# A change to a kernel

A Trainium2 kernel in raw Bass. Each change is traced through the code before it is run; then its result is given, and at the end why.

## The inputs

From the reference program:

~~~python
D_MODEL = 2048
BATCH = 1
SEQ = 256
DEPTH = 2
N_A_LAYERS = DEPTH // 2
N_B_LAYERS = DEPTH - N_A_LAYERS
RWKV_HEAD = 64
RWKV_HEADS = D_MODEL // RWKV_HEAD
D_DECAY_LORA = max(32, int(round(1.8 * D_MODEL ** 0.5 / 32)) * 32)
D_AAA_LORA = max(32, int(round(1.8 * D_MODEL ** 0.5 / 32)) * 32)
D_GATE_LORA = max(32, int(round(0.6 * D_MODEL ** 0.8 / 32)) * 32)
GN_EPS = 64e-5
MOBA_HEAD_DIM = 128
MOBA_HEADS = D_MODEL // MOBA_HEAD_DIM
MOBA_BLOCK = 256
MOBA_TOPK = 3
MOBA_Q_CHUNK = 32
NEG = -1e30
D_FF = ((8 * D_MODEL // 3 + 255) // 256) * 256
ALPHA = (2 * DEPTH) ** 0.25
BETA = (8 * DEPTH) ** -0.25
LN_EPS = 1e-5
kernel_name = "yoco_rwkv7_moba_deepnorm"
_drawn_inputs = setup_inputs
def setup_inputs(seed: int = 0) -> dict:
    key = jax.random.key(seed)
    ks = iter(jax.random.split(key, 40))
    f32 = jnp.float32
    D, F, H, N = D_MODEL, D_FF, RWKV_HEADS, RWKV_HEAD
    A, Bn = N_A_LAYERS, N_B_LAYERS
    HD = MOBA_HEADS * MOBA_HEAD_DIM
    def dense(shape, fan_in, scale=1.0):
        return jax.random.normal(next(ks), shape, f32) * (scale * fan_in ** -0.5)
    def noise(shape, s):
        return jax.random.normal(next(ks), shape, f32) * s
    ratio = jnp.arange(D, dtype=f32) / (D - 1)
    w0_base = -6.0 + 5.0 * ratio ** 0.85 + 0.5
    return {
        "x": jax.random.normal(next(ks), (BATCH, SEQ, D), f32),
        "a_mix": jax.random.uniform(next(ks), (A, 6, D), f32, 0.1, 0.9),
        "a_w_r": dense((A, D, D), D),
        "a_w_k": dense((A, D, D), D),
        "a_w_v": dense((A, D, D), D),
        "a_w_o": dense((A, D, D), D, BETA),
        "a_w0": w0_base[None, :] + noise((A, D), 0.1),
        "a_w1": dense((A, D, D_DECAY_LORA), D, 0.1),
        "a_w2": dense((A, D_DECAY_LORA, D), D_DECAY_LORA, 0.1),
        "a_a0": noise((A, D), 0.1),
        "a_a1": dense((A, D, D_AAA_LORA), D, 0.1),
        "a_a2": dense((A, D_AAA_LORA, D), D_AAA_LORA, 0.1),
        "a_g1": dense((A, D, D_GATE_LORA), D),
        "a_g2": dense((A, D_GATE_LORA, D), D_GATE_LORA),
        "a_k_k": 0.85 + noise((A, D), 0.02),
        "a_k_a": 1.0 + noise((A, D), 0.02),
        "a_r_k": -0.04 + noise((A, H, N), 0.02),
        "a_lnx_w": 1.0 + noise((A, D), 0.02),
        "a_lnx_b": noise((A, D), 0.02),
        "kv_w_k": dense((D, HD), D),
        "kv_w_v": dense((D, HD), D),
        "b_w_q": dense((Bn, D, HD), D),
        "b_w_o": dense((Bn, HD, D), HD, BETA),
        "ffn_w_gate": dense((DEPTH, D, F), D),
        "ffn_w_up": dense((DEPTH, D, F), D),
        "ffn_w_down": dense((DEPTH, F, D), F, BETA),
        "ln1_w": 1.0 + noise((DEPTH, D), 0.02),
        "ln1_b": noise((DEPTH, D), 0.02),
        "ln2_w": 1.0 + noise((DEPTH, D), 0.02),
        "ln2_b": noise((DEPTH, D), 0.02),
    }
def setup_inputs(seed=0):
    import zlib
    import numpy as np
    out = dict(_drawn_inputs(seed))
    spreads = {}
    factors = {'a_w1': 8.0,
     'a_w2': 8.0,
     'a_a0': 5.771,
     'a_a1': 8.0,
     'a_a2': 8.0,
     'a_k_k': 8.0,
     'a_k_a': 8.0,
     'a_r_k': 7.811,
     'a_lnx_w': 8.0,
     'a_lnx_b': 8.0}
    for name, (base, spread) in spreads.items():
        noise = np.random.default_rng([zlib.crc32(name.encode()), seed]).standard_normal(out[name].shape)
        drawn = base * np.exp(spread * noise) if base else spread * noise
        out[name] = __import__('jax').numpy.asarray(drawn.astype(out[name].dtype))
    for name, factor in factors.items():
        out[name] = (out[name] * factor).astype(out[name].dtype)
    return out
~~~

## The kernel

This version passes the check below. Parts that the changes do not touch are left out, as marked.

~~~python
from contextlib import ExitStack
import numpy as np
import concourse.bass as bass
from concourse import mybir
F32 = mybir.dt.float32
F32R = mybir.dt.float32r
ALU = mybir.AluOpType
ACT = mybir.ActivationFunctionType
AX = mybir.AxisListType
P = 128
D = 2048
T = 256
TT = T // P
KT = D // P
NB = 512
NJ = D // NB
# ... lines 17 to 19 left out
KC = 2
# ... lines 21 to 27 left out
LR = 96
# ... lines 29 to 46 left out
    {"inner1": 4, "outer1": 2, "inner2": 2, "state1": 2, "inner3": 2, "outer3": 2, "inner4": 2, "outer4": 2, "inner5": 2},
)
WHOLE = 4
ZOUT = [(0, ch) for ch in range(WHOLE, 7)] + [(1, ch) for ch in range(7)] + [(0, 7), (1, 7)]
ZMADE = {4: 1, 5: 2, 6: 3, 0: 4, 1: 5, 2: 6, 3: 7, 7: 8}
STEPS = 8
# ... lines 53 to 58 stand in the diff
LN_EPS = 1e-5
GN_EPS = 64e-5
NEG = -1e30
SCALE = float(P) ** -0.5
DECAY = float(np.exp(-0.5))
C_ID, C_TI, C_IND, C_I64, C_LM, C_AR, C_CAP = np.cumsum(
    [0, P, P, 2, CHUNK, LEVELS * CHUNK, 2 * CHUNK]).tolist()
C_END = C_CAP + 3 * P
def constants():
# ... lines 68 to 71 left out
    c[:, C_ID:C_ID + P] = s == t
# ... lines 73 to 98 left out
class Count:
    def __init__(self, sem):
        self.sem, self.base, self.n = sem, 0, 0
    def up(self, ins):
        ins.then_inc(self.sem, 1)
# ... lines 104 to 113 left out
def trunk(nc, x, rows, rwkv_rows, lora, w, consts, ln_rows, y):
    with ExitStack() as ctx:
        def sem(name):
            return ctx.enter_context(nc.semaphore(name))
        def sb(name, shape, dt=F32, stack=ctx):
            return stack.enter_context(nc.sbuf_tensor(name, shape, dt))
# ... lines 120 to 125 left out
        nsmall = sb("nsmall", [P, 48])
# ... lines 127 to 139 left out
        ident = sb("ident", [P, P])
        mixT = sb("mixT", [P, 6 * KT])
        lnT = sb("lnT", [P, 2 * 2 * 2 * KT])
        pad_big = sb("pad_big", [P, 32])
        with ExitStack() as early:
            big = sb("big", [P, 124 * 256], stack=early)
# ... lines 146 to 150 left out
        ps = ctx.enter_context(nc.psum_tensor("ps", [P, 8, NB], F32))
        def carve(base, at, *shape):
            n = int(np.prod(shape))
            v = base[:, at:at + n]
            if len(shape) == 1:
                return v
            names = "abcd"[:len(shape)]
            return v.rearrange(f"p ({' '.join(names)}) -> p {' '.join(names)}", **{q: n for q, n in zip(names[:-1], shape[:-1])})
        KB = 256
        K_ = carve(big, 0, TT, D)
        L_ = carve(big, 16 * KB, TT, D)
        hw = carve(big, 32 * KB, T)
        ha = carve(big, 33 * KB, T)
        hg = carve(big, 34 * KB, 2, T)
        mtmp = carve(big, 36 * KB, 2, KC, T)
        R_ = carve(big, 40 * KB, TT, D)
        KN_ = carve(big, 56 * KB, TT, D)
        A_ = carve(big, 72 * KB, TT, D)
        xT = carve(big, 88 * KB, KT, T + 1)
        V_ = carve(big, 88 * KB, TT, D)
        xxT = carve(big, 104 * KB + KB // 2, KT, T)
        LK = big[:, 16 * KB:96 * KB].rearrange("p (n x) -> p n x", n=2)
        rowsn = carve(big, 121 * KB, P)
        rowsl = carve(big, 122 * KB, P)
        xn = K_
# ... lines 176 to 181 stand in the diff
        def tmp(place, *shape):
            n = int(np.prod(shape))
            p = places[place]
            p[1] += n
            assert p[1] <= p[2], place
            return carve(p[0], p[1] - n, *shape)
        masks = carve(big, 121 * KB, C_CAP - C_TI)
# ... lines 189 to 199 left out
        S = tmp("a2t", 2, 3, CHUNK)
        PC = carve(pad_ring, 0, 3, 2, 4)
        y_sq = carve(big, 32 * KB, TT, 2 * P)
        parb, parw = carve(a2t, 28 * KB, 2, 2 * P), carve(a2t, 30 * KB, 2, 2 * P)
        g2p = [tmp("rec2", 2, 2 * P) for _ in range(3)]
        E = carve(big, 36 * KB, 2, TT, 2 * P)
        BH = (A_, K_)
        rk = carve(big, 32 * KB, NB)
        ntmp = carve(big, 36 * KB, TT, NB)
        zf = carve(big, 104 * KB + KB // 2, WHOLE * KC, T)
        rawf = raw[:].rearrange("p s k n -> p s (k n)").rearrange("p s (k n) -> p s k n", k=FK)
        H = carve(common, 0, TT, D)
        Zn = carve(common, 16 * KB, TT, D)
        hF = carve(a2t, KT * T, KT, T)
        gtmp = carve(common, 32 * KB, TT, NB)
        wb = carve(big, 40 * KB, 2, D)
        wb_last = carve(a2t, 0, 2, D)
        land = carve(big, 88 * KB, PLAIN, KC, NB)
# ... lines 218 to 220 left out
        held_hi = [spare[:, 0], spare[:, 2], done_k[0], carve(held, 32 * KB, KC, NB)]
        held_lo = [spare[:, 1], spare[:, 3], done_k[1], done[:, :, KC * NB:KC * NB + NB]]
        Kn = carve(big, 40 * KB, TT, D)
        Vn = carve(big, 56 * KB, TT, D)
        Qn = carve(big, 72 * KB, TT, D)
        okept = carve(big, 88 * KB, KEPT, 2, T)
        QKT = [carve(big, (100 + 4 * n) * KB, 2, 4 * P) for n in range(2)]
        Sm = [carve(big, (108 + 3 * n) * KB, 2, 3 * P) for n in range(2)]
        PT = [carve(big, (114 + 3 * n) * KB, 2, 3 * P) for n in range(2)]
        cap = carve(big, 120 * KB, 3 * P)
        raw_landed = [sem(f"raw_landed{s}") for s in range(RING)]
# ... lines 232 to 239 stand in the diff
            sem(n) for n in ("lmix_done", "lora1_made", "lora1_copied", "ones_set", "lora2_made", "lora2_copied"))
        mix_done, mixhi_done, act_ready = sem("mix_done"), sem("mixhi_done"), sem("act_ready")
        dve_step = sem("dve_step")
        masks_in, h0_in, wb_in, cap_in = (sem(n) for n in ("masks_in", "h0_in", "wb_in", "cap_in"))
        cum_made, cum_read, decay_done, nat_done = (sem(n) for n in ("cum_made", "cum_read", "decay_done", "nat_done"))
        ix_set, iz_made, iz_set, ixt_made, ixt_set, first_set, moved = (
            sem(n) for n in ("ix_set", "iz_made", "iz_set", "ixt_made", "ixt_set", "first_set", "moved"))
        y_centred, y_squared = sem("y_centred"), sem("y_squared")
        names = ("tr_made arT_set bkT_set g_made g_set av_made av_set uhw_made uhw_set "
                 "post_made s_made s_set y_made y_set")
        lq = [{n: sem(f"lane{s}_{n}") for n in names.split()} for s in range(2)]
        zz_done, idle_set, y_normed, pool_step = (sem(n) for n in ("zz_done", "idle_set", "y_normed", "pool_step"))
        parb_in, parw_in = ([sem(f"{n}{s}") for s in range(2)] for n in ("parb_in", "parw_in"))
        g2_in = [sem(f"g2_in{s}") for s in range(3)]
        bonus_set, last_z = sem("bonus_set"), sem("last_z")
        npar_in, rk_in, sq_asked, sq_done = (sem(n) for n in ("npar_in", "rk_in", "sq_asked", "sq_done"))
        fill_landed = [sem(f"fill_landed{s}") for s in range(RING)]
        fill_used, fill_copied = sem("fill_used"), sem("fill_copied")
        ix_turned, xt_kept = sem("ix_turned"), sem("xt_kept")
        nk_done = sem("nk_done")
        gate_made, gate_kept = sem("gate_made"), sem("gate_kept")
        z_tr, z_tr_done = sem("z_tr"), sem("z_tr_done")
        zt_kept, zhi_done, w_used = sem("zt_kept"), sem("zhi_done"), sem("w_used")
        tile_done = sem("tile_done")
        xhat_done, ln_tr, ln_aff, ln_hi, h_done = (sem(n) for n in ("xhat_done", "ln_tr", "ln_aff", "ln_hi", "h_done"))
        h_tr, hhi_done, hlo_done = (sem(n) for n in ("h_tr", "hhi_done", "hlo_done"))
        qk_tr, qkt_set, s_made, nm_set, p_set, p_normed, pt_made, pt_set, o_made, o_kept, ohi_set, olo_set, s_read = (
            sem(n) for n in ("qk_tr", "qkt_set", "s_made", "nm_set", "p_set", "p_normed", "pt_made", "pt_set", "o_made", "o_kept", "ohi_set", "olo_set", "s_read"))
        y_out = sem("y_out")
        block = ctx.enter_context(nc.Block())
        @block.sync
        def _(sp):
            def chunk(c, s, src):
                if not isinstance(c, int) or c >= RING:
                    sp.wait_ge(split_done, c - (RING - 1))
                sp.dma_start(raw[:, s], src.rearrange("(k p) n -> p k n", p=P)).then_inc(raw_landed[s], 16)
            def stream(c0, mats, kt, col):
                for n, m in enumerate(mats):
# ... lines 278 to 280 left out
            def stream_first(c0, m, done):
                for ch in range(CJ):
                    rows = m[ch * KC * P:(ch + 1) * KC * P, 0:NB]
                    if c0 + ch in LANDED:
                        s = ch % RING
                        sp.wait_ge(raw_landed[s], (c0 // RING + 1) * 16)
                        sp.wait_ge(chunk_used, done)
                        sp.dma_start(land[:, ch - RING], rows.rearrange("(k p) n -> p k n", p=P)).then_inc(raw_landed[s], 16)
                    else:
                        chunk(c0 + ch, ch % RING, rows)
            def stream_next(c0, m, cs):
                for ch in range(CJ):
                    rows = m[ch * KC * P:(ch + 1) * KC * P, cs]
                    if ch < PLAIN:
                        sp.wait_ge(chunk_used, c0 - CJ + ch + 1)
                        sp.wait_ge(raw_landed[ch], ((c0 + ch) // RING) * 16)
                        sp.dma_start(raw[:, ch], rows.rearrange("(k p) n -> p k n", p=P)).then_inc(raw_landed[ch], 16)
                    else:
                        chunk(c0 + ch, ch % RING, rows)
            def blocks(c0, mats, kt, n, n0=0):
                per = len(mats) * kt // KC
                if per % RING:
                    with sp.Fori(0, n // 2) as i:
                        for b in range(2):
                            for j in range(kt // KC):
                                c = b * (kt // KC) + j
                                chunk(i * (2 * per) + (c0 + c), c % RING,
                                      mats[0][j * KC * P:(j + 1) * KC * P, bass.ds(i * (2 * NB) + (n0 + b) * NB, NB)])
                else:
                    with sp.Fori(0, n) as i:
                        stream(i * per + c0, mats, kt, bass.ds(i * NB + n0 * NB, NB))
# ... lines 312 to 319 stand in the diff
            blocks(PH["proj"][0] + NJ * CJ, [w["r"]], KT, NJ)
            blocks(PH["proj"][0] + 2 * NJ * CJ, [w["v"]], KT, SOLID)
            def load_g2(g):
                if g >= 3:
                    sp.wait_ge(gate_made, g - 2)
                sp.dma_start(g2p[g % 3], lora["g2"][:, g * 2 * P:(g + 1) * 2 * P].rearrange("(k p) n -> p k n", p=P)).then_inc(g2_in[g % 3], 16)
            for n in range(LATE * KT // FK):
                if n == RING:
                    sp.wait_ge(chunk_used, PH["wo"][0])
# ... lines 329 to 331 left out
                cs = slice((EARLY + n // (KT // FK)) * 2 * P, (EARLY + n // (KT // FK) + 1) * 2 * P)
                if n < RING:
                    sp.wait_ge(split_done, PH["wo"][0] - RING + n + 1)
                else:
                    sp.wait_ge(fill_used, n - RING + 1)
                sp.dma_start(rawf[:, s], w["v"][ch * FK * P:(ch + 1) * FK * P, cs].rearrange("(k p) n -> p k n", p=P)).then_inc(fill_landed[s], 16)
            for g in range(3, GROUPS):
                load_g2(g)
            for g in range(WHOLE):
                sp.wait_ge(fill_used, LATE * KT // FK - RING + g + 1)
                sp.dma_start(raw[:, g], w["o"][g * KC * P:(g + 1) * KC * P, 0:NB].rearrange("(k p) n -> p k n", p=P)).then_inc(fill_landed[g], 16)
            for e, (b, ch) in enumerate(ZOUT):
                if e < RING:
                    sp.wait_ge(w_used, e + 1)
# ... lines 346 to 348 left out
            stream_next(PH["up0"][0] + CJ, w["up"][0], slice(0, NB))
# ... lines 350 to 352 left out
            stream_next(PH["kvq"][0] + CJ, w["kv_k"], slice(NB, 2 * NB))
            blocks(PH["kvq"][0] + 2 * CJ, [w["kv_k"]], KT, NJ - 2, 2)
            for n, m in enumerate(("kv_v", "q")):
                blocks(PH["kvq"][0] + (n + 1) * NJ * CJ, [w[m]], KT, NJ)
            for e, (b, ch) in enumerate(OUT):
# ... lines 358 to 360 left out
            stream_next(PH["up1"][0] + CJ, w["up"][1], slice(0, NB))
# ... lines 362 to 364 left out
            for t in range(TT):
                for b in range(NJ):
                    cs = slice(b * NB, (b + 1) * NB)
                    sp.wait_ge(h_done, 3 * TT + t * NJ + b + 1)
                    sp.dma_start(yv[:, t, cs], Zn[:, t, cs]).then_inc(y_out, 16)
            sp.wait_ge(y_out, 16 * TT * NJ)
        @block.gpsimd
        def _(pool):
            xv = x[0].rearrange("(t p) d -> p t d", p=P)
            nc.gpsimd.memset(idle[:], 0.0).then_inc(idle_set, 1)
            pool.wait_ge(idle_set, 1)
# ... lines 376 to 388 stand in the diff
                nc.gpsimd.dma_start(dst[LR:LR + 1], lora[bias]).then_inc(wa2_in, 16)
            pool.wait_ge(rows_made, 2)
            nc.gpsimd.dma_start(masks, consts[:, C_TI:C_CAP]).then_inc(masks_in, 16)
            pool.wait_ge(lora1_made, 3)
            nc.gpsimd.dma_start(R_, rwkv_rows[0:2].partition_broadcast(P)).then_inc(npar_in, 16)
            pool.wait_ge(lora2_made, 2 * NJ)
# ... lines 395 to 398 left out
            def load_row(dst, row, g, landed):
                nc.gpsimd.dma_start(dst[:, g % 2], rwkv_rows[row, g * 2 * P:(g + 1) * 2 * P].partition_broadcast(P)).then_inc(landed[g % 2], 16)
# ... lines 401 to 412 left out
            def naturals(g):
                cs = slice(g * 2 * P, (g + 1) * 2 * P)
                Pi, Pn, Pe = E[:, 0], E[:, 1], L_[:, :, cs]
# ... lines 416 to 424 left out
            def bonus(g):
                cs = slice(g * 2 * P, (g + 1) * 2 * P)
# ... lines 427 to 433 left out
            def finish(g):
                yv, vv, gv = (m[:, :, g * 2 * P:(g + 1) * 2 * P] for m in (R_, KN_, L_))
# ... lines 436 to 474 left out
            nc.gpsimd.dma_start(cap, consts[:, C_CAP:C_END]).then_inc(cap_in, 16)
# ... lines 476 to 481 left out
        def _(pe):
            mm, tr = nc.tensor.matmul, nc.tensor.transpose
            def chunk(c, ch, parity, kt, hi, lo):
                s = (ch + (CF * parity if kt == FT else 0)) % RING
                pe.wait_ge(split_done, c + (ch + 1))
                for k2 in range(KC):
                    k = ch * KC + k2
                    for t in range(TT):
                        o, tok = ps[:, 2 * parity + t, :], slice(t * P, (t + 1) * P)
                        mm(o, hi[:, k, tok], whi[:, s, k2, :], start=(k == 0), stop=False)
                        mm(o, hi[:, k, tok], wlo[:, s, k2, :], start=False, stop=False)
                        last = mm(o, lo[:, k, tok], whi[:, s, k2, :], start=False, stop=(k == kt - 1))
                last.then_inc(chunk_used, 1)
            def job(c, u, parity, kt, hi, lo):
                pe.wait_ge(bank_free[parity], u + 1)
                for ch in range(kt // KC):
                    chunk(c, ch, parity, kt, hi, lo)
            def last_job(c, u, kt, hi, lo):
                per = kt // KC
                kept = 2 * RING if c + per == CHUNKS else RING
                pe.wait_ge(bank_free[1], u + 1)
                for ch in range(per - kept):
                    chunk(c, ch, 1, kt, hi, lo)
                for t in range(TT):
                    tok = slice(t * P, (t + 1) * P)
                    for ch in range(per - kept, per):
# ... lines 508 to 511 left out
                        for k2 in range(KC):
                            k = ch * KC + k2
                            mm(ps[:, 2 + t, :], hi[:, k, tok], wh[:, k2, :], start=False, stop=False)
                            mm(ps[:, 2 + t, :], hi[:, k, tok], wl[:, k2, :], start=False, stop=False)
                            last = mm(ps[:, 2 + t, :], lo[:, k, tok], wh[:, k2, :], start=False, stop=(k == kt - 1))
# ... lines 517 to 523 left out
            def first_job(c, u, ready, ready0):
                pe.wait_ge(bank_free[0], u + 1)
                for ch in range(CJ):
                    pe.wait_ge(ready, ready0 + ch + 1)
                    chunk(c, ch, 0, KT, ahi, alo)
            def jobs(c0, j0, n, kt, hi, lo):
                per = kt // KC
# ... lines 531 to 575 stand in the diff
            def at(g, a, h):
                return (4 * g + 2 * a + h) * HD
            def columns(g, a, h):
                return slice(at(g, a, h), at(g, a, h) + HD)
            def decays(g):
                cs = slice(g * 2 * P, (g + 1) * 2 * P)
# ... lines 582 to 584 left out
                mm(ps[:, 4], tri_i, L_[:, :, cs], start=True, stop=True)
                for a in range(2):
                    for t in range(TT):
                        last = mm(ps[:, 6, 4 * a + 2 * t:4 * a + 2 * t + 2], L_[:, t, (2 * g + a) * P:(2 * g + a + 1) * P], ind, start=True, stop=True)
                last.then_inc(cum_made, 1)
            def transposes_of(g):
                for a, q in enumerate(lq):
# ... lines 592 to 595 left out
                    pairs = slice((2 * g + a) * P, (2 * g + a + 1) * P)
                    arT = A_of(a).rearrange("p (n u t c) -> p n t u c", n=2, u=2, t=TT)
                    bkT = B_of(a).rearrange("p (n t c) -> p n t c", n=2, t=TT)
                    for t in range(TT):
                        tr(arT[:, 0, t], KN_[:, t, pairs], ident[:])
                        tr(arT[:, 1, t], R_[:, t, pairs], ident[:])
                    for n in range(2):
                        for t in range(TT):
                            last = tr(bkT[:, n, t], BH[n][:, t, pairs], ident[:])
                    last.then_inc(q["tr_made"], 1)
            def products(g, a):
# ... lines 607 to 609 left out
                for x in range(2):
                    for t in range(TT):
                        for u in range(2):
                            for h in range(2):
                                last = mm(ps[half(u), 4 + 2 * a + h, (x * TT + t) * P:(x * TT + t + 1) * P], BK[half(h), a, x, t, half(u)],
# ... lines 615 to 757 left out
            def out_parts(n):
                for _ in range(n):
                    g, k2, t = part[0] // 4, part[0] // 2 % 2, part[0] % 2
# ... lines 761 to 822 left out
                    values(s + 1)
                if s + 2 < GROUPS:
                    decays(s + 2)
            for n in range(3):
                c, j = n * NJ * CJ, n * NJ
                first_job(c, j // 2, act_ready, n * (KT // KC))
# ... lines 829 to 834 stand in the diff
            for b in range(2):
                pe.wait_ge(bank_free[b], 6)
            transposes_of(0)
            fill(6)
            for a in range(2):
                products(0, a)
# ... lines 841 to 869 left out
            def z_chunk(e):
                b, ch = ZOUT[e]
                if ch == 0:
                    pe.wait_ge(bank_free[b], j // 2 + 1)
                pe.wait_ge(z_tr_done, ZMADE[ch])
                pe.wait_ge(split_done, c + e + 1)
                for k2 in range(KC):
                    k = ch * KC + k2
                    for t in range(TT):
                        o, tok, s = ps[:, 2 * b + t, :], slice(t * P, (t + 1) * P), e % RING
                        mm(o, ahi[:, k, tok], whi[:, s, k2, :], start=(b == 1 and k == 0), stop=False)
                        mm(o, ahi[:, k, tok], wlo[:, s, k2, :], start=False, stop=False)
                        last = mm(o, alo[:, k, tok], whi[:, s, k2, :], start=False, stop=(k == KT - 1))
# ... lines 883 to 888 left out
            def normed_job(n, name):
# ... lines 890 to 909 left out
                pe.wait_ge(bank_free[0], j // 2 + 1)
# ... lines 911 to 921 left out
            def ffn(layer):
                c0, j0 = PH[f"up{layer}"]
                u0 = layer * FB
                def h_transposes(i):
                    pe.wait_ge(bank_free[1], i + (j0 // 2 + 2 - u0))
# ... lines 927 to 938 left out
                pe.wait_ge(bank_free[0], j // 2 + 1)
# ... lines 940 to 952 left out
            def heads_tr(i):
                pe.wait_ge(bank_free[i // 2 % 2], (j + i // 2) // 2 + 2)
# ... lines 955 to 990 left out
            def out_chunk(e):
                b, ch = OUT[e]
                if ch == 0:
                    pe.wait_ge(bank_free[b], PH["ao"][1] // 2 + 1)
                pe.wait_ge(olo_set, ch + 1)
                pe.wait_ge(split_done, PH["ao"][0] + e + 1)
                for k2 in range(KC):
                    k = ch * KC + k2
                    for t in range(TT):
# ... lines 1000 to 1002 left out
                        last = mm(o, alo[:, k, tok], whi[:, s, k2, :], start=False, stop=(k == KT - 1))
                last.then_inc(chunk_used, 1)
            def linear(p, n):
                b, ch = p // 2 + 1, p % 2 * 4 + n
                if ch == 0:
                    pe.wait_ge(bank_free[b % 2], (j + b) // 2 + 1)
# ... lines 1009 to 1040 left out
        def _(act):
            A = nc.scalar.activation
            def split_hi(c, u, n):
                for ch in range(n):
                    s = (c + ch if isinstance(c, int) else ch) % RING
                    act.wait_ge(raw_landed[s], ((c + ch) // RING + 1 if isinstance(c, int) else u + ch // RING + 1) * 16)
                    src = raw[:, s]
                    if isinstance(c, int) and c + ch in LANDED:
                        src = land[:, LANDED[c + ch]]
                        act.wait_ge(chunk_used, c + ch - LANDED[c + ch] - RING)
# ... lines 1051 to 1063 stand in the diff
            act.wait_ge(lora1_made, 1)
            A(hw[0:LR], ps[0:LR, 4, 0:T], ACT.Tanh).then_inc(lora1_copied, 1)
# ... lines 1066 to 1082 stand in the diff
                        split_hi(i * (2 * CJ) + (c0 + b * CJ + RING), i * (2 * CJ // RING) + (c0 + b * CJ + RING) // RING, CJ)
                        act.wait_ge(chunk_used, i * (2 * CJ) + (c0 + (b + 1) * CJ))
                        nc.scalar.copy(dst[:, :, bass.ds(i * (2 * NB) + (col + b * NB), NB)], ps[:, 2 * b:2 * b + 2, :]).then_inc(bank_free[b], 1)
            def decays(g):
                act.wait_ge(cum_made, g + 1)
                act.wait_ge(nk_done, NJ)
# ... lines 1089 to 1091 left out
                A(PC[:, g % 3].rearrange("p l c -> p (l c)"), ps[:, 6, 0:8], ACT.Exp)
                A(E[:, 0], ci, ACT.Exp)
                A(E[:, 1], ci, ACT.Exp, scale=-1.0).then_inc(cum_read, 1)
            def own_decays(g):
                cs = slice(g * 2 * P, (g + 1) * 2 * P)
                A(L_[:, :, cs], L_[:, :, cs], ACT.Exp, scale=DECAY).then_inc(decay_done, 1)
            def evacuate(c0, b, dst):
                act.wait_ge(chunk_used, c0 + (b + 1) * CJ)
                nc.scalar.copy(dst[:, :, b * NB:(b + 1) * NB], ps[:, 2 * (b % 2):2 * (b % 2) + 2, :]).then_inc(bank_free[b % 2], 1)
            def square(n):
                act.wait_ge(sq_asked, n + 1)
                A(ntmp, KN_[:, :, n * NB:(n + 1) * NB], ACT.Square).then_inc(sq_done, 1)
            def project_first(n, dst, squares):
                for b in range(NJ - 1 if n < 2 else SOLID):
# ... lines 1106 to 1114 left out
                    evacuate(n * NJ * CJ, b, dst)
                if n < 2:
                    c = (n * NJ + NJ - 1) * CJ + RING
                    for g in range(CJ):
                        split_hi(c + g, (c + g) // RING, 1)
                        if g:
                            operand_hi(n + 1, g - 1)
                    operand_hi(n + 1, CJ - 1)
                    evacuate(n * NJ * CJ, NJ - 1, dst)
# ... lines 1124 to 1126 left out
            act.wait_ge(bank_free[0], 6)
            act.wait_ge(bank_free[1], 6)
            def turned(g, a):
# ... lines 1130 to 1135 left out
                nc.scalar.copy(BK[:, a], ps[:, 5 + 2 * a].rearrange("p (n t c) -> p n t c", n=2, t=TT)).then_inc(q["bkT_set"], 1)
# ... lines 1137 to 1139 left out
            def value_part(g, a):
                q = lq[a]
                act.wait_ge(q["av_made"], g + 1)
                dst = L_[:, :, (2 * g + a) * P:(2 * g + a + 1) * P].rearrange("p t (h c) -> p h t c", h=2)
                src = ps[:, 5 + 2 * a, 0:2 * P].rearrange("p (h t c) -> p h t c", h=2, t=TT)
                (nc.scalar.copy(dst, src) if a else move(dst, src)).then_inc(q["av_set"], 1)
            def outer(g, l, aside=None):
                act.wait_ge(ixt_made, 5 * g + l)
                if l < 5:
                    nc.scalar.copy(XT[g % 2][:, 0], ps[:, 0, T:2 * T]).then_inc(xt_kept, 1)
# ... lines 1150 to 1153 left out
                else:
                    nc.scalar.copy(XT[g % 2][:, 0], ps[:, 0, T:2 * T])
                    nc.scalar.copy(XT[g % 2][:, 1], ps[:, 2, 0:T]).then_inc(ixt_set, 1)
            def keep(g):
                act.wait_ge(fill_used, (g - EARLY + 1) * (KT // FK))
                nc.scalar.copy(V_[:, :, g * 2 * P:(g + 1) * 2 * P], ps[:, 3, :].rearrange("p (t c) -> p t c", t=TT)).then_inc(fill_copied, 1)
# ... lines 1160 to 1162 left out
            def squares(g):
                act.wait_ge(y_centred, g + 1)
                A(y_sq, R_[:, :, g * 2 * P:(g + 1) * 2 * P], ACT.Square).then_inc(y_squared, 1)
            def solutions(g, a):
# ... lines 1167 to 1169 left out
                (nc.scalar.copy(UHW[:, a], src) if a else move(UHW[:, a], src)).then_inc(q["uhw_set"], 1)
# ... lines 1171 to 1176 left out
            def keep_gate(g):
                act.wait_ge(gate_made, g + 1)
                nc.scalar.copy(L_[:, :, g * 2 * P:(g + 1) * 2 * P], ps[:, 3, :].rearrange("p (t c) -> p t c", t=TT)).then_inc(gate_kept, 1)
            def keep_zt(g, bank):
                act.wait_ge(z_tr, g + 1)
                nc.scalar.copy(zf[:, KC * g:KC * (g + 1)], ps[:, bank, :].rearrange("p (k t) -> p k t", k=KC)).then_inc(zt_kept, 1)
# ... lines 1183 to 1241 left out
            def z_hi(g, src):
# ... lines 1243 to 1245 left out
                nc.scalar.copy(ahi[:, k], src).then_inc(zhi_done, 1)
# ... lines 1247 to 1266 left out
            def norm_affine(n, c0):
# ... lines 1268 to 1281 left out
                nc.scalar.copy(whi[:, PLAIN], raw[:, PLAIN]).then_inc(hi_done, 1)
                affine(1)
            def held_out():
                act.wait_ge(bank_free[0], (PH["down1"][1] + NJ - 2) // 2 + 2)
                for ch in range(CHUNKS - 2 * RING, CHUNKS):
# ... lines 1287 to 1290 left out
                    nc.scalar.copy(whi[:, s] if late else held_hi[ch - CHUNKS + 2 * RING], raw[:, s]).then_inc(hi_done, 1)
            def ffn(layer):
                c0, _ = PH[f"up{layer}"]
                u0 = layer * FB
                def hidden_hi(i, f0):
                    act.wait_ge(h_tr, i + 1)
                    A(hThi[:, f0, :], ps[:, 4:6, :].rearrange("p a (k t) -> p (a k) t", k=2), ACT.Copy).then_inc(hhi_done, 1)
                split_hi(c0 + RING, c0 // RING + 1, CJ)
                act.wait_ge(chunk_used, c0 + CJ)
                A(gtmp, ps[:, 0:2, :], ACT.Silu).then_inc(bank_free[0], 1)
                split_hi(c0 + RING + CJ, c0 // RING + 1 + CJ // RING, CJ)
                act.wait_ge(h_done, (1 if layer == 0 else 3) * TT)
                with act.Fori(0, FB - 1) as i:
# ... lines 1304 to 1308 left out
                    A(gtmp, ps[:, 0:2, :], ACT.Silu).then_inc(bank_free[0], 1)
# ... lines 1310 to 1319 left out
            for b in range(2):
# ... lines 1321 to 1324 left out
                nc.scalar.copy(Kn[:, :, b * NB:(b + 1) * NB], ps[:, 2 * b:2 * b + 2, :]).then_inc(bank_free[b], 1)
# ... lines 1326 to 1328 left out
            def keep_q(b):
                act.wait_ge(chunk_used, q0 + (b + 1) * CJ)
                nc.scalar.copy(Qn[:, :, b * NB:(b + 1) * NB], ps[:, 2 * (b % 2):2 * (b % 2) + 2, :]).then_inc(bank_free[b % 2], 1)
            def probs(i):
                sm, mx = Sm[i % 2], asm[i % 2]
# ... lines 1334 to 1338 left out
            def keep_pt(i):
                act.wait_ge(pt_made, i + 1)
                nc.scalar.copy(PT[i % 2], ps[:, 4:6, 0:3 * P]).then_inc(pt_set, 1)
            def keep_out(i):
                act.wait_ge(o_made, i + 1)
                if i < KEPT:
                    nc.scalar.copy(okept[:, i], ps[:, 6:8, 0:T]).then_inc(o_kept, 1)
                    return
                act.wait_ge(chunk_used, min(PH["ao"][0], PH["ao"][0] - CJ + i + 1))
                nc.scalar.copy(ahi[:, 2 * i:2 * i + 2], ps[:, 6:8, 0:T]).then_inc(ohi_set, 1)
            def hand_over(i):
                act.wait_ge(chunk_used, PH["ao"][0] - CJ + i + 1)
                nc.scalar.copy(ahi[:, 2 * i:2 * i + 2], okept[:, i]).then_inc(ohi_set, 1)
# ... lines 1352 to 1385 left out
        def _(dve):
# ... lines 1387 to 1391 left out
            def rsqrt_seed(dst, src, t):
                I32 = mybir.dt.int32
                then(V.tensor_scalar(t.bitcast(I32), src.bitcast(I32), 1, None, ALU.logical_shift_right))
                then(V.tensor_scalar(dst.bitcast(I32), t.bitcast(I32), -1.0, float(0x5F3759DF), ALU.mult, ALU.add))
            def newton(dst, src, t):
                then(V.tensor_tensor(t, dst, dst, ALU.mult))
                then(V.scalar_tensor_tensor(out=t, in0=t, scalar=-0.5, in1=src, op0=ALU.mult, op1=ALU.mult))
                then(V.scalar_tensor_tensor(out=dst, in0=t, scalar=1.5, in1=dst, op0=ALU.add, op1=ALU.mult))
            def rsqrt(dst, src, t):
                rsqrt_seed(dst, src, t)
                for _ in range(3):
                    newton(dst, src, t)
            def split_lo(c, n, s0=0):
                for ch in range(n):
                    s = (s0 + ch) % RING
                    dve.wait_ge(hi_done, c + (ch + 1))
                    src = land[:, LANDED[c + ch]] if isinstance(c, int) and c + ch in LANDED else raw[:, s]
                    V.tensor_tensor(wlo[:, s], src, whi[:, s].bitcast(F32), ALU.subtract).then_inc(split_done, 1)
# ... lines 1410 to 1429 stand in the diff
                    dve.wait_ge(chunk_used, n * NJ * CJ - CJ + g + 1)
                if n < 2 and (g >= 2 or n):
                    dve.wait_ge(act_ready, n * (KT // KC) + g - 1)
                for k2 in range(KC):
                    k = g * KC + k2
                    ins = mixed(xxT[:, k] if n == 2 else mtmp[:, g % 2, k2], m, k)
                ins.then_inc(mix_done, 1)
            def tail(n, g):
                dve.wait_ge(mixhi_done, n * (KT // KC) + g + 1)
                V.tensor_tensor(alo[:, g * KC:(g + 1) * KC], xxT[:, g * KC:(g + 1) * KC] if n == 2 else mtmp[:, g % 2],
                                ahi[:, g * KC:(g + 1) * KC].bitcast(F32), ALU.subtract).then_inc(act_ready, 1)
            def normalise(n, part):
                cs = slice(n * NB, (n + 1) * NB)
                kn, b_, k_ = (m[:, :, cs] for m in (KN_, A_, K_))
                k_k, k_a = (bcast_row(R_[:, j, cs]) for j in range(2))
                nr = [nsmall[:, 16 * j:16 * (j + 1)] for j in range(3)]
# ... lines 1446 to 1450 left out
                if part == 0:
                    dve.wait_ge(bank_free[n % 2], 2 + n // 2)
# ... lines 1453 to 1455 left out
                elif part == 1:
# ... lines 1457 to 1463 left out
                elif part == 2:
                    then(V.scalar_tensor_tensor(out=ntmp, in0=b_, scalar=1.0, in1=k_a, op0=ALU.subtract, op1=ALU.mult))
# ... lines 1466 to 1469 left out
            def bonus(n):
                cs = slice(n * NB, (n + 1) * NB)
                dve.wait_ge(bank_free[n % 2], 4 + n // 2)
# ... lines 1473 to 1560 left out
            def group_norm(i, part):
# ... lines 1562 to 1572 left out
                elif part == 1:
                    V.tensor_tensor(heads(yv), heads(yv), per_head(gsm[:, 1]), ALU.subtract).then_inc(y_centred, 1)
# ... lines 1575 to 1639 left out
            def z_lo(g, src):
                k = slice(g * KC, (g + 1) * KC)
                dve.wait_ge(zhi_done, ZMADE[g])
                V.tensor_tensor(alo[:, k], src, ahi[:, k].bitcast(F32), ALU.subtract).then_inc(z_tr_done, 1)
# ... lines 1644 to 1671 left out
            def residual(c0, kt, n):
# ... lines 1673 to 1681 left out
                for b in range(NJ):
                    for ch in range(at, ends[b]):
# ... lines 1684 to 1687 left out
                        V.tensor_tensor(wl, raw[:, s], wh.bitcast(F32), ALU.subtract).then_inc(split_done, 1)
# ... lines 1689 to 1695 left out
                    V.scalar_tensor_tensor(out=Zn[:, :, cs], in0=H[:, :, cs], scalar=ALPHA, in1=ps[:, 2 * (b % 2):2 * (b % 2) + 2, :],
                                           op0=ALU.mult, op1=ALU.add).then_inc(bank_free[b % 2], 1)
                    dve.wait_ge(bank_free[b % 2], (c_jobs[n] + b) // 2 + 2)
                    for t in range(TT):
                        V.bn_stats(stats[:, t, b, :], Zn[:, t, cs])
            def last_block(c0, kt, n, t):
# ... lines 1702 to 1713 left out
                else:
                    ins.then_inc(bank_free[1], 1)
                    dve.wait_ge(bank_free[1], (c_jobs[n] + NJ - 1) // 2 + 2)
# ... lines 1717 to 1729 left out
            def centred(t, b):
                cs = slice(b * NB, (b + 1) * NB)
                V.tensor_scalar(Zn[:, t, cs], Zn[:, t, cs], mv[:, t, 0:1], rstd[:, t:t + 1], ALU.subtract, ALU.mult).then_inc(xhat_done, 1)
            def split_act(n, g):
# ... lines 1734 to 1736 left out
                V.tensor_tensor(alo[:, k], hF[:, k], ahi[:, k].bitcast(F32), ALU.subtract).then_inc(ln_hi, 1)
# ... lines 1738 to 1764 left out
            def ffn(layer):
                c0, j0 = PH[f"up{layer}"]
                u0 = layer * FB
                def multiply(c_end, up_seen):
                    dve.wait_ge(bank_free[0], up_seen)
                    dve.wait_ge(chunk_used, c_end)
                    V.tensor_tensor(gtmp, gtmp, ps[:, 2:4, :], ALU.mult).then_inc(bank_free[1], 1)
                def hidden_lo(i, f0):
                    dve.wait_ge(hhi_done, i + 1)
                    V.tensor_tensor(hTlo[:, f0, :], ps[:, 4:6, :].rearrange("p a (k t) -> p (a k) t", k=2),
                                    hThi[:, f0, :].bitcast(F32), ALU.subtract).then_inc(hlo_done, 1)
# ... lines 1776 to 1800 left out
            def maxima(i):
                sm, mx = Sm[i % 2], asm[i % 2][:, 0]
# ... lines 1803 to 1809 left out
                V.tensor_scalar(mx, mx, NEG / SCALE, -SCALE, ALU.max, ALU.mult).then_inc(nm_set, 1)
# ... lines 1811 to 1817 left out
            def out_lo(i):
                dve.wait_ge(ohi_set, i + 1)
                V.tensor_tensor(alo[:, 2 * i:2 * i + 2], okept[:, i] if i < KEPT else ps[:, 6:8, 0:T],
                                ahi[:, 2 * i:2 * i + 2].bitcast(F32), ALU.subtract).then_inc(olo_set, 1)
# ... lines 1822 to 1851 left out
            for t in range(TT):
                last_block(PH["down1"][0], FT, 3, t)
                for b in range(NJ):
                    cs = slice(b * NB, (b + 1) * NB)
                    V.scalar_tensor_tensor(out=Zn[:, t, cs], in0=Zn[:, t, cs], scalar=mv[:, t, 0:1], in1=wb_last[:, 0, cs],
                                           op0=ALU.subtract, op1=ALU.mult).then_inc(xhat_done, 1)
# ... lines 1858 to 1863 left out
def kernel(**inputs):
# ... lines 1865 to 1874 left out
    rows = give("mix_rows", i["a_mix"][0].reshape(6 * KT, P))
    rwkv_rows = give("rwkv_rows", np.stack([i["a_k_k"][0], i["a_k_a"][0], i["a_r_k"][0].reshape(D), i["a_lnx_w"][0], i["a_lnx_b"][0]]))
    lora = {m: give("lora_" + m, i["a_" + m][0]) for m in ("w1", "w2", "a1", "a2", "g1", "g2")}
# ... lines 1878 to 1886 left out
~~~

## The check

Each version is built for the chip and then run in the instruction-level simulator with its race detector on. The run must end, and the outputs must be finite and agree with the reference within bounds. A version can fail by a data race, a semaphore race, a deadlock, NaN or inf, wrong values, a read of memory that it has not written, or a refusal by the build. The simulator fills memory that was never written with NaN and refuses most reads of bytes that still belong to an earlier tile.

## Change 1, to the kernel above

~~~diff
--- before.py
+++ after.py
@@ -53,6 +53,8 @@
 KEPT = 4
 OUT = [(0, ch) for ch in range(6)] + [(1, ch) for ch in range(6)] + [(0, 6), (0, 7), (1, 6), (1, 7)]
 LEVELS = 6
+RING2 = KT // 2
+LORA_BANKS = (4, 2, 6)
 HEADS = 16
 DEPTH = 2
 ALPHA = float((2 * DEPTH) ** 0.25)
@@ -176,6 +178,8 @@
         w1 = carve(big, 56 * KB, KT, LR)
         a1 = carve(big, 62 * KB, KT, LR)
         g1 = carve(big, 40 * KB, KT, LG)
+        mix_w, mix_g = carve(big, 16 * KB, RING2, T), carve(big, 24 * KB, RING2, T)
+        mix_a = carve(big, 72 * KB, KT, T)
         w2 = carve(big, 0, D)
         a2 = carve(big, 8 * KB, D)
         places = {"a2t": [a2t, 0, 28 * KB], "rec2": [rec2, 0, 8192]}
@@ -232,8 +236,9 @@
         hi_done, split_done, chunk_used = sem("hi_done"), sem("split_done"), sem("chunk_used")
         bank_free = [sem("bank_free0"), sem("bank_free1")]
         x_in = [sem(f"x_in{b}") for b in range(NJ)]
-        rows_in, g1_in, wa2_in, id_in = (sem(n) for n in ("rows_in", "g1_in", "wa2_in", "id_in"))
-        wa1_in = [sem("w1_in"), sem("a1_in")]
+        rows_in, lnrows_in, wa2_in, id_in = (sem(n) for n in ("rows_in", "lnrows_in", "wa2_in", "id_in"))
+        lora1_in = [sem(f"lora1_in{q}") for q in range(NJ)]
+        lora1_step = sem("lora1_step")
         xt_made, xt_copied, xx_done, rows_made = (
             sem(n) for n in ("xt_made", "xt_copied", "xx_done", "rows_made"))
         lmix_done, lora1_made, lora1_copied, ones_set, lora2_made, lora2_copied = (
@@ -312,8 +317,10 @@
             xv = x[0].rearrange("(t p) d -> p t d", p=P)
             for b in range(NJ):
                 cs = slice(b * NB, (b + 1) * NB)
+                if b:
+                    sp.wait_ge(x_in[b - 1], 16)
                 sp.dma_start(xn[:, :, cs], xv[:, :, cs]).then_inc(x_in[b], 16)
-            sp.wait_ge(wa1_in[1], 16)
+            sp.wait_ge(lora1_in[NJ - 1], 48)
             stream(0, [w["k"]], KT, slice(0, NB))
             for b in range(1, NJ):
                 stream(b * CJ, [w["k"]], KT, slice(b * NB, (b + 1) * NB))
@@ -376,13 +383,12 @@
             def wait_aside(k, ready, value):
                 pool.wait_ge(ready, value)
                 nc.gpsimd.tensor_tensor(idle[:, k:k + 1], idle[:, 0:1], idle[:, 0:1], ALU.mult)
-            nc.gpsimd.dma_start(ident[:], consts[:, C_ID:C_ID + P]).then_inc(id_in, 16)
-            nc.gpsimd.dma_start(rowsn[0:6 * KT], rows).then_inc(rows_in, 16)
-            nc.gpsimd.dma_start(rowsl, ln_rows.rearrange("a b n (k p) -> (a b n k) p", p=P)).then_inc(rows_in, 16)
-            pool.wait_ge(x_in[1], 16)
-            nc.gpsimd.dma_start(w1, lora["w1"].rearrange("(k p) n -> p k n", p=P)).then_inc(wa1_in[0], 16)
-            nc.gpsimd.dma_start(a1, lora["a1"].rearrange("(k p) n -> p k n", p=P)).then_inc(wa1_in[1], 16)
-            nc.gpsimd.dma_start(g1, lora["g1"].rearrange("(k p) n -> p k n", p=P)).then_inc(g1_in, 16)
+            for q in range(NJ):
+                if q:
+                    pool.wait_ge(x_in[min(q, 2)], 16)
+                k = slice(q * (KT // NJ), (q + 1) * (KT // NJ))
+                for dst, m in ((w1, "w1"), (a1, "a1"), (g1, "g1")):
+                    nc.gpsimd.dma_start(dst[:, k], lora[m][q * NB:(q + 1) * NB].rearrange("(k p) n -> p k n", p=P)).then_inc(lora1_in[q], 16)
             pool.wait_ge(xt_made, KT // KC)
             for dst, m, bias in ((w2, "w2", "w0"), (a2, "a2", "a0")):
                 nc.gpsimd.dma_start(dst[0:LR], lora[m]).then_inc(wa2_in, 16)
@@ -531,45 +537,57 @@
                 with pe.Fori(0, n // 2) as i:
                     for b in range(2):
                         job(i * (2 * per) + (c0 + b * per), i + j0 // 2, b, kt, hi, lo)
-            pe.wait_ge(id_in, 16)
-            pe.wait_ge(rows_in, 32)
-            tr(ps[:, 0, 0:6 * KT], rowsn[0:6 * KT], ident[0:6 * KT, 0:6 * KT]).then_inc(rows_made, 1)
-            tr(ps[:, 2, 0:P], rowsl, ident[:]).then_inc(rows_made, 1)
-            for g in range(KT // KC):
+            def x_turned(g):
                 pe.wait_ge(x_in[g * KC * P // NB], 16)
-                if g >= 4:
-                    pe.wait_ge(xt_copied, g - 3)
+                if g >= 3:
+                    pe.wait_ge(xt_copied, g - 2)
                 for k2 in range(KC):
                     for t in range(TT):
                         k = g * KC + k2
-                        last = tr(ps[:, 4 + g % 4, k2 * T + t * P:k2 * T + (t + 1) * P], xn[:, t, k * P:(k + 1) * P], ident[:])
+                        last = tr(ps[:, g % 3, k2 * T + t * P:k2 * T + (t + 1) * P], xn[:, t, k * P:(k + 1) * P], ident[:])
                 last.then_inc(xt_made, 1)
+            def lora_step(k):
+                last = k == KT - 1
+                if k % (KT // NJ) == 0:
+                    pe.wait_ge(lora1_in[k // (KT // NJ)], 48)
+                pe.wait_ge(lmix_done, 3 * k + 1)
+                w = mm(ps[0:LR, 4, 0:T], w1[:, k, :], mix_w[:, k % RING2, :], start=(k == 0), stop=last)
+                pe.wait_ge(lmix_done, 3 * k + 2)
+                a = mm(ps[0:LR, 5, 0:T], a1[:, k, :], mix_a[:, k, :], start=(k == 0), stop=last)
+                if last:
+                    w.then_inc(lora1_made, 1)
+                    a.then_inc(lora1_made, 1)
+                pe.wait_ge(lmix_done, 3 * k + 3)
+                for m in range(2):
+                    g = mm(ps[:, 6 + m, 0:T], g1[:, k, m * P:(m + 1) * P], mix_g[:, k % RING2, :], start=(k == 0), stop=last)
+                g.then_inc(lora1_made if last else lora1_step, 1)
+            pe.wait_ge(id_in, 16)
+            x_turned(0)
+            pe.wait_ge(rows_in, 16)
+            tr(ps[:, 3, 0:6 * KT], rowsn[0:6 * KT], ident[0:6 * KT, 0:6 * KT]).then_inc(rows_made, 1)
+            x_turned(1)
+            for g in range(KT // KC):
+                for k2 in range(KC):
+                    lora_step(g * KC + k2)
+                for n in range(2 * g + 2, min(2 * g + 4, KT // KC)):
+                    x_turned(n)
+                if g == 0:
+                    pe.wait_ge(lnrows_in, 16)
+                    pe.wait_ge(bank_free[0], 1)
+                    tr(ps[:, 3, 0:P], rowsl, ident[:]).then_inc(rows_made, 1)
             pe.wait_ge(xt_copied, KT // KC)
-            for n, (m, buf) in enumerate(((w1, L_), (a1, A_))):
-                pe.wait_ge(wa1_in[n], 16)
-                mx = buf.rearrange("p t (k n) -> p (t k) n", n=T)
-                for k in range(KT):
-                    if k % KC == 0:
-                        pe.wait_ge(lmix_done, n * KT + k + KC)
-                    last = mm(ps[0:LR, 4 + n, 0:T], m[:, k, :], mx[:, k, :], start=(k == 0), stop=(k == KT - 1))
-                last.then_inc(lora1_made, 1)
-            pe.wait_ge(g1_in, 16)
-            mx = L_.rearrange("p t (k n) -> p (t k) n", n=T)
-            for k in range(KT):
-                pe.wait_ge(lmix_done, 2 * KT + k + 1)
-                for m in range(2):
-                    last = mm(ps[:, 6 + m, 0:T], g1[:, k, m * P:(m + 1) * P], mx[:, k, :], start=(k == 0), stop=(k == KT - 1))
-            last.then_inc(lora1_made, 1)
+            for b in range(2):
+                pe.wait_ge(bank_free[b], 1)
             pe.wait_ge(wa2_in, 64)
             pe.wait_ge(ones_set, 2)
             for n in range(2 * NJ):
-                if n < 2:
-                    pe.wait_ge(lora1_copied, 2 + 2 * n)
-                if n >= 2:
-                    pe.wait_ge(lora2_copied, n - 1)
+                if n % 2 == 0 and n < 4:
+                    pe.wait_ge(lora1_copied, 2 + n)
+                if n >= 3:
+                    pe.wait_ge(lora2_copied, n - 2)
                 h, m = ((hw, w2), (ha, a2))[n // NJ]
                 for t in range(TT):
-                    last = mm(ps[:, 4 + 2 * (n % 2) + t, :], h[0:LR + 1, t * P:(t + 1) * P],
+                    last = mm(ps[:, LORA_BANKS[n % 3] + t, :], h[0:LR + 1, t * P:(t + 1) * P],
                               m[0:LR + 1, (n % NJ) * NB:(n % NJ + 1) * NB], start=True, stop=True)
                 last.then_inc(lora2_made, 1)
             A_of, B_of = (lambda a: ps[:, 4 + 2 * a]), (lambda a: ps[:, 5 + 2 * a])
@@ -829,6 +847,8 @@
                 if n == 2:
                     pe.wait_ge(masks_in, 16)
                     decays(0)
+                if n == 0:
+                    pe.wait_ge(lora2_copied, 2 * NJ)
                 job(c + CJ, j // 2, 1, KT, ahi, alo)
                 if n < 2:
                     jobs(c + 2 * CJ, j + 2, NJ - 2, KT, ahi, alo)
@@ -1051,13 +1071,20 @@
                     elif not isinstance(c, int) or c + ch >= RING:
                         act.wait_ge(chunk_used, c + (ch - RING + 1))
                     nc.scalar.copy(whi[:, s], src).then_inc(hi_done, 1)
-            act.wait_ge(rows_made, 2)
-            nc.scalar.copy(mixT[:], ps[:, 0, 0:6 * KT]).then_inc(bank_free[0], 1)
-            nc.scalar.copy(lnT[:], ps[:, 2, 0:P]).then_inc(bank_free[1], 1)
+            nc.scalar.dma_start(ident[:], consts[:, C_ID:C_ID + P]).then_inc(id_in, 16)
+            nc.scalar.dma_start(rowsn[0:6 * KT], rows).then_inc(rows_in, 16)
+            nc.scalar.dma_start(rowsl, ln_rows.rearrange("a b n (k p) -> (a b n k) p", p=P)).then_inc(lnrows_in, 16)
             for g in range(KT // KC):
                 act.wait_ge(xt_made, g + 1)
-                nc.scalar.copy(xT[:, g * KC:(g + 1) * KC, 1:T + 1], ps[:, 4 + g % 4, :].rearrange("p (k t) -> p k t", k=KC)).then_inc(xt_copied, 1)
+                nc.scalar.copy(xT[:, g * KC:(g + 1) * KC, 1:T + 1], ps[:, g % 3, :].rearrange("p (k t) -> p k t", k=KC)).then_inc(xt_copied, 1)
+                if g == 0:
+                    act.wait_ge(rows_made, 1)
+                    nc.scalar.copy(mixT[:], ps[:, 3, 0:6 * KT]).then_inc(bank_free[0], 1)
+                elif g == 3:
+                    act.wait_ge(rows_made, 2)
+                    nc.scalar.copy(lnT[:], ps[:, 3, 0:P]).then_inc(bank_free[1], 1)
             split_hi(0, 0, RING)
+            A(nsmall[:, 1:2], ident[:, 0:1], ACT.Tanh)
             def operand_hi(n, g):
                 act.wait_ge(mix_done, n * (KT // KC) + g + 1)
                 nc.scalar.copy(ahi[:, g * KC:(g + 1) * KC], xxT[:, g * KC:(g + 1) * KC] if n == 2 else mtmp[:, g % 2]).then_inc(mixhi_done, 1)
@@ -1066,17 +1093,14 @@
             act.wait_ge(lora1_made, 2)
             nc.scalar.copy(ha[0:LR], ps[0:LR, 5, 0:T]).then_inc(lora1_copied, 1)
             A(nsmall[:, 0:1], ident[:, 0:1], ACT.Sigmoid)
-            for g in range(4):
-                operand_hi(0, g)
             act.wait_ge(lora1_made, 3)
             for m in range(2):
                 A(hg[:, m], ps[:, 6 + m, 0:T], ACT.Sigmoid).then_inc(lora1_copied, 1)
             for n in range(2 * NJ):
                 act.wait_ge(lora2_made, n + 1)
                 dst = (L_, A_)[n // NJ][:, :, (n % NJ) * NB:(n % NJ + 1) * NB]
-                A(dst, ps[:, 4 + 2 * (n % 2):6 + 2 * (n % 2), :], ACT.Sigmoid).then_inc(lora2_copied, 1)
-                if n < 4:
-                    operand_hi(0, 4 + n)
+                A(dst, ps[:, LORA_BANKS[n % 3]:LORA_BANKS[n % 3] + 2, :], ACT.Sigmoid).then_inc(lora2_copied, 1)
+                operand_hi(0, n)
             def project(c0, n, dst, col=0):
                 with act.Fori(0, n // 2) as i:
                     for b in range(2):
@@ -1410,20 +1434,21 @@
             then(V.memset(xT[:, :, 0:1], 0.0))
             V.memset(hw[LR:LR + 1], 1.0).then_inc(ones_set, 1)
             V.memset(ha[LR:LR + 1], 1.0).then_inc(ones_set, 1)
-            dve.wait_ge(bank_free[0], 1)
             def mixed(out, m, k):
                 return V.scalar_tensor_tensor(out=out, in0=xxT[:, k], scalar=mixT[:, m * KT + k:m * KT + k + 1], in1=xT[:, k, 1:T + 1],
                                               op0=ALU.mult, op1=ALU.add)
-            for n, (m, buf) in enumerate(((1, L_), (4, A_), (5, L_))):
-                mx = buf.rearrange("p t (k n) -> p (t k) n", n=T)
-                if n == 2:
-                    dve.wait_ge(lora1_made, 1)
-                for k in range(KT):
-                    if n == 0 and k % KC == 0:
-                        dve.wait_ge(xt_copied, k // KC + 1)
-                        V.tensor_tensor(xxT[:, k:k + KC], xT[:, k:k + KC, 0:T], xT[:, k:k + KC, 1:T + 1], ALU.subtract).then_inc(xx_done, 1)
-                        dve.wait_ge(xx_done, k // KC + 1)
-                    mixed(mx[:, k], m, k).then_inc(lmix_done, 1)
+            for k in range(KT):
+                if k % KC == 0:
+                    dve.wait_ge(xt_copied, k // KC + 1)
+                    V.tensor_tensor(xxT[:, k:k + KC], xT[:, k:k + KC, 0:T], xT[:, k:k + KC, 1:T + 1], ALU.subtract).then_inc(xx_done, 1)
+                    dve.wait_ge(xx_done, k // KC + 1)
+                if k == 0:
+                    dve.wait_ge(bank_free[0], 1)
+                if k >= RING2:
+                    dve.wait_ge(lora1_step, k - RING2 + 1)
+                mixed(mix_w[:, k % RING2], 1, k).then_inc(lmix_done, 1)
+                mixed(mix_a[:, k], 4, k).then_inc(lmix_done, 1)
+                mixed(mix_g[:, k % RING2], 5, k).then_inc(lmix_done, 1)
             split_lo(0, RING)
             def mix(n, m, g):
                 if n:
~~~

### Trace

1. The hunks, in order.
 - Constants: `RING2` = 8, `LORA_BANKS` = (4, 2, 6).
 - Views in `big`: `mix_w` at 16 KB, `mix_g` at 24 KB, `mix_a` at 72 KB.
 - Semaphores: `g1_in` and `wa1_in` go; `lnrows_in`, `lora1_in[0..3]` and `lora1_step` come.
 - Sync: the x loads are chained, and the wait before the k stream is now on `lora1_in[3]`.
 - Pool: the ident and row loads leave; w1, a1 and g1 are loaded in quarters.
 - PE: x transposes use banks 0 to 2, rows use bank 3, lora steps are interleaved over k, and lora2 rotates over three bank pairs. A wait on `lora2_copied` stands before the first parity-1 job.
 - ACT: three DMAs, copies from the new banks, a Tanh into `nsmall[:, 1:2]`, and `operand_hi(0, n)` after each lora2 copy.
 - DVE: one loop over k writes three mixes per k.

2. Spaces, in units of KB = 256 floats. `mix_w` is 8*256 = 2048 floats, so 16 to 24; `mix_g` is 24 to 32; `mix_a` is 4096 floats, so 72 to 88. Live beside them: `xn` 0 to 16, `hw/ha/hg` 32 to 36, `mtmp` 36 to 40, `g1` 40 to 56 (two 128-column halves per k), `w1` 56 to 62, `a1` 62 to 68, `xT` 88 to about 104.06, `xxT` 104.5 to 120.5, `rowsn` at 121, `rowsl` at 122. Nothing overlaps while live. The views add no memory.

3. Do the quarter loads have a single meaning for each wait? For q = 1, `k = slice(4, 8)` and rows 512 to 1023 rearrange to k = 4, p = 128, which fits `dst[:, k]`. Three DMAs each add 16 to `lora1_in[q]`, and PE waits for 48, the total. The Trainium skill's DMA page warns that intermediate counts over concurrent DMAs prove nothing; 48 is the full count, so the wait is sound. `id_in`, `rows_in` and `lnrows_in` have one DMA each and are waited at 16.

4. Can the chained loads lock? Sync waits `x_in[b-1]`, and nothing delays x load 0. Pool waits x_in[1], x_in[2], x_in[2], all posted without Pool. Sync then waits for `lora1_in[3]`, whose issue depends only on x_in[2]. No cycle.

5. x transposes. Group g uses bank `g % 3`. For g = 3 PE waits `xt_copied` 1, the copy of group 0 from bank 0; for g = 7, bank 1, it waits 5, the copy of group 4. Each reuse is ordered. `xn` is read after `x_in[g*256//512]`, so groups 6 and 7 wait x_in[3].

6. Is there a deadlock among PE, ACT and DVE? PE: x_turned(0), rows, x_turned(1), steps 0 and 1, x_turned(2), x_turned(3), ln rows, steps 2 and 3, and so on. ACT copies group 0, waits `rows_made` 1 (already issued by PE after x_turned(0)), and raises `bank_free[0]`. DVE at k = 0 has `xt_copied` 1 and then `bank_free[0]` 1, and writes the first mix. Step 0 then runs. x_turned(2) needs no copy. x_turned(3) needs copy 0. The ln transpose needs `bank_free[0]` 1. ACT after copying group 3 waits `rows_made` 2, which PE posts just after x_turned(3), before steps 2 and 3. x_turned(6) needs copy 3, raised before that ACT wait. Group 7 is issued in the g = 2 trip, and steps 6 to 15 need only copies up to 8. No loop closes.

7. Bank 3: rows are written, ACT reads them into mixT, `bank_free[0]` becomes 1, and only then does PE write `rowsl` there. The lnT copy raises `bank_free[1]`. Both are one increment each as before, so later counts such as `bank_free[b]` 6 keep their meaning.

8. Ring reuse of the mixes. DVE at k = 8 waits `lora1_step` 1, raised by the last g1 matmul of step 0; at k = 15 it waits 8, step 7. The matmuls on `mix_w` and `mix_a` precede that one on PE, and the TensorE page says matmuls complete in program order, so slot 0 is free when rewritten. Step 15 raises `lora1_made`, not `lora1_step`, and no wait asks for more than 8. `lmix_done` reaches 3k+1, 3k+2, 3k+3 in the order DVE writes w, a, g.

9. Four accumulations are open at once: banks 4, 5, 6 and 7. Each has its own bank, so `start=(k == 0)` in one clears no bits of another. `lora1_made` goes 1, 2, 3 from w, a, g at k = 15; ACT reads bank 4 after 1, bank 5 after 2, banks 6 and 7 after 3. PE writes no further into a bank whose count was posted.

10. lora2 by hand. n = 0: banks 4 and 5, waits `lora1_copied` 2, so both `hw` and `ha` are copied out. n = 1: banks 2 and 3; bank 2 last held x group 5, covered by `xt_copied` 8, and bank 3 held lnT, covered by `bank_free[1]` 1. n = 2: banks 6 and 7, waits `lora1_copied` 4, after both hg reads. n = 3: banks 4 and 5 again, waits `lora2_copied` 1. n = 7: banks 2 and 3, waits 5, the copy of n = 4. `ha` for n = 4 was ready at count 2, and `ones_set` 2 and `wa2_in` 64 stand ahead.

11. Does the first projection collide with lora2 in banks 2 and 3? `first_job` writes banks 0 and 1, emptied by `xt_copied` 8. Before `job(c + CJ, 0, 1, ...)` stands `pe.wait_ge(lora2_copied, 2 * NJ)`, so n = 7 in banks 2 and 3 has been read. `decays(0)` in banks 4 and 6 comes at n == 2, after that wait.

12. SBUF reuse: ACT writes sigmoid output to `L_` (16 to 32) and `A_` (72 to 88) after `lora2_made`, which follows every lora1 matmul on PE, which follow all 48 DVE writes. The w2/a2 loads into `xn` wait `xt_made` 8. `R_` over `g1` waits `lora1_made` 3, now the final step. Masks over `rowsn/rowsl` wait `rows_made` 2.

13. Could the later `operand_hi(0, n)` starve something? ACT takes `lora2_made` n+1, copies, then waits `mix_done` n+1. `mix(0, m, 2)` on DVE waits `act_ready` 1, which `tail(0, 0)` raises after `mixhi_done` 1, posted in ACT's n = 0 trip. PE's lora2 depends on ACT's copies, not on mix. All eight groups 0 to 7 are covered. The loop that calls mix and tail is left out, but the printed waits are met in group order.

14. ACT's Tanh reads `ident` with no wait of its own. `xt_made` came from PE after `id_in` 16, so the load has landed. `nsmall[:, 1:2]` belongs to `normalise` later, behind many ACT counts. `split_hi(0, 0, RING)` before the lora copies needs only raw loads from sync, and `split_lo` follows DVE's whole k loop. SP and ACT both use plain DMAs, legal there.

15. No printed fault remains. The riskiest access is lora2 and the first parity-1 job sharing banks 2 and 3, closed by `pe.wait_ge(lora2_copied, 2 * NJ)`; next is the ring of mixes, closed by `dve.wait_ge(lora1_step, k - RING2 + 1)`. The forecast is a pass, with residual doubt for lines not printed.

Verdict before the run: it passes the check (chance of passing: 86 in 100).

### Result

The version passed the check. It also gave the right result on a Trainium2 chip.

## Why change 1 passed

A near version failed with a data race:

~~~text
PsumBankConflict: PSUM bank conflict (core 0): Activation READ(ps) and the earlier PE WRITE(ps) both use PSUM bank 3, partitions 0-31, and nothing orders them: the earlier instruction is PE instruction #10 and engine Activation is only synchronized with PE instructions through #5.
Prior Instruction I-2122 :  PE Matmult wait:S[lnrows_in]>=16 out=[dt.float32@ps_set+1664:[[4096, 128], [1, 128]]] in=[dt.float32@ident_set:[[128, 128], [1, 128]], dt.float32@big_set+31232:[[31744, 128], [1, 128]]] start_tensor_calc=True stop_tensor_calc=True is_transpose=True tile_size=(128, 128) tile_position=(0, 0)  update:S[rows_made]++1
[cut]
~~~

From that version to this one:

~~~diff
--- before.py
+++ after.py
@@ -567,6 +567,4 @@
             tr(ps[:, 3, 0:6 * KT], rowsn[0:6 * KT], ident[0:6 * KT, 0:6 * KT]).then_inc(rows_made, 1)
             x_turned(1)
-            pe.wait_ge(lnrows_in, 16)
-            tr(ps[:, 3, P:2 * P], rowsl, ident[:]).then_inc(rows_made, 1)
             for g in range(KT // KC):
                 for k2 in range(KC):
@@ -574,4 +572,8 @@
                 for n in range(2 * g + 2, min(2 * g + 4, KT // KC)):
                     x_turned(n)
+                if g == 0:
+                    pe.wait_ge(lnrows_in, 16)
+                    pe.wait_ge(bank_free[0], 1)
+                    tr(ps[:, 3, 0:P], rowsl, ident[:]).then_inc(rows_made, 1)
             pe.wait_ge(xt_copied, KT // KC)
             for b in range(2):
@@ -1079,9 +1081,9 @@
                     act.wait_ge(rows_made, 1)
                     nc.scalar.copy(mixT[:], ps[:, 3, 0:6 * KT]).then_inc(bank_free[0], 1)
-                elif g == 1:
+                elif g == 3:
                     act.wait_ge(rows_made, 2)
-                    nc.scalar.copy(lnT[:], ps[:, 3, P:2 * P]).then_inc(bank_free[1], 1)
+                    nc.scalar.copy(lnT[:], ps[:, 3, 0:P]).then_inc(bank_free[1], 1)
             split_hi(0, 0, RING)
-            A(nsmall[:, 0:1], ident[:, 0:1], ACT.Tanh)
+            A(nsmall[:, 1:2], ident[:, 0:1], ACT.Tanh)
             def operand_hi(n, g):
                 act.wait_ge(mix_done, n * (KT // KC) + g + 1)
~~~

The delicate place is PSUM bank 3. Both row transposes use it: `rowsn` goes to `ps[:, 3, 0:6 * KT]`, which ACT copies to `mixT`, and `rowsl` follows into the same bank.

Here `pe.wait_ge(bank_free[0], 1)` stands before the second transpose. Its only increment by then comes from ACT's `mixT` copy, so the write follows the read. ACT's wait on `rows_made` 2 then orders the `lnT` copy after that write.

The near version lacked that wait and wrote `ps[:, 3, P:2 * P]` straight after `x_turned(1)`. The message names the write by `S[lnrows_in]>=16` and offset 1664 = 3*512 + 128, from `rowsl` at 31232 = 122*256. Counting transposes, 4 + 1 + 4 + 1 makes it PE #10; #5 is the `rowsn` transpose that raised `rows_made` 1. The reader is not printed; it is likely the `mixT` copy, since the `lnT` copy waits for `rows_made` 2.

Disjoint columns did not help. The PSUM page of the Trainium skill gives the rule: two engines on one bank and quadrant collide whatever the address. The message states the missing order. The near version was not run on a chip as far as shown.

The trace in hindsight. The forecast was right. Step 7 decided it: it closes the bank 3 handover with `bank_free[0]`, which is what the near run lacked, though step 15 ranked banks 2 and 3 as riskier. Step 9 is false in "PE writes no further into a bank whose count was posted": lora2 n = 0 rewrites banks 4 and 5, and n = 2 banks 6 and 7, held back by `lora1_copied` 2 and 4, as step 10 itself says. Step 13 is false in "not on mix": n = 4 waits `lora2_copied` 2, which ACT posts only after `operand_hi(0, 0)` has waited for `mix_done` 1. No printed wait closes that into a cycle. Step 13 rested on a left-out mix and tail loop; the passing run settles that it did not hang there.

To carry over. When a change moves two transposes into one PSUM bank and quadrant, check that the second write waits for the other engine's read of the first, or that this read waits for the second write, even where their columns are disjoint.
